# A change to a kernel

A Trainium2 kernel in raw Bass. Each change is traced through the code before it is run; then its result is given, and at the end why.

## The inputs

From the reference program:

~~~python
D_MODEL = 1024
BATCH = 1
SEQ = 1024
DEPTH = 1
CTX_LEN = 256
GRID_W = 64
D_MIX = D_MODEL
D_CONV = D_MIX // 2
D_RWKV = D_MIX - D_CONV
RWKV_HEAD = 64
RWKV_HEADS = D_RWKV // RWKV_HEAD
W_LORA = 64
A_LORA = 64
G_LORA = 128
N_DIR = 2
D_FF = ((8 * D_MODEL // 3 + 127) // 128) * 128
PROJ = 3 * D_CONV + 3 * D_RWKV + W_LORA + A_LORA + G_LORA
RMS_EPS = 1e-6
GN_EPS = 64e-5
DECAY_SCALE = math.exp(-0.5)
HEAD_DIM = 64
FOX_HEADS = 8
SB_HEADS = 4
POOL_GROUPS = 4
POOL_WINDOWS = (2, 4, 8, 16)
POOL_GROUP_DIM = 64
FOX_W = FOX_HEADS * HEAD_DIM
SB_W = SB_HEADS * HEAD_DIM
POOL_W = POOL_GROUPS * POOL_GROUP_DIM
D_MIX_2 = FOX_W + POOL_W + SB_W
Q_BLOCK = 128
EPS = 1e-6
NEG = -1e30
IN_SPLITS = (
    FOX_W, FOX_W, FOX_W, FOX_W,
    FOX_HEADS,
    POOL_W, POOL_W,
    SB_W, SB_W, SB_W, SB_W,
)
D_IN = sum(IN_SPLITS)
_drawn_inputs = setup_inputs
def setup_inputs(seed=0):
    out = dict(first_inputs(seed))
    for name, value in second_inputs(seed + 1).items():
        if name != "x":
            out[name + "_2"] = value
    return out
def setup_inputs(seed=0):
    import zlib
    import numpy as np
    out = dict(_drawn_inputs(seed))
    spreads = {}
    factors = {'ctx': 8.0,
     'c_ctx': 8.0,
     'ada_b': 3.484,
     'rw_w0': 2.736,
     'rw_w_up': 7.157,
     'rw_k_k': 8.0,
     'rw_k_a': 7.414,
     'rw_ln_g': 4.995,
     'rw_ln_b': 8.0,
     'ffn_conv_b': 8.0,
     'norm_g_2': 5.069,
     'q_norm_g_2': 8.0,
     'k_norm_g_2': 8.0,
     'pool_scale_2': 8.0}
    for name, (base, spread) in spreads.items():
        noise = np.random.default_rng([zlib.crc32(name.encode()), seed]).standard_normal(out[name].shape)
        drawn = base * np.exp(spread * noise) if base else spread * noise
        out[name] = __import__('jax').numpy.asarray(drawn.astype(out[name].dtype))
    for name, factor in factors.items():
        out[name] = (out[name] * factor).astype(out[name].dtype)
    return out
~~~

## The kernel

This version passes the check below. Parts that the changes do not touch are left out, as marked.

~~~python
import numpy as np
import concourse.bass as bass
import concourse.mybir as mybir
from contextlib import ExitStack
F32 = mybir.dt.float32
F32R = mybir.dt.float32r
BF16 = mybir.dt.bfloat16
ALU = mybir.AluOpType
ACT = mybir.ActivationFunctionType
P = 128
D = 1024
KD = D // P
SEQ, CTX = 1024, 256
TOK = CTX + SEQ
HEAD = 64
CH = 512
PAIRS = CH // P
NFF = 22
GRID_W = 64
GRID_H = SEQ // GRID_W
C = 64
# ... lines 22 to 26 left out
BANK = 512
# ... lines 28 to 36 left out
CONS = {}
# ... lines 38 to 42 left out
NCON, NKEPT = _at, CONS["tri"][0]
def bc(ap, axis, n):
    shape = list(ap.shape)
    return ap.unsqueeze(axis).broadcast_to(shape[:axis] + [n] + shape[axis:])
# ... lines 47 to 65 left out
def product(nc, out, w_hi, w_lo, x_hi, x_lo, nk, cols):
    for k in range(nk):
        for n, (w, x) in enumerate(((w_hi, x_hi), (w_hi, x_lo), (w_lo, x_hi))):
            last = nc.tensor.matmul(out, w[:, k, :], x[:, k, cols], start=(k == 0 and n == 0),
                                    stop=(k == nk - 1 and n == 2))
# ... lines 71 to 80 stand in the diff
    MODS, MODS_FIRST = 32, 14
    MOD_SLOT = [i % 6 for i in range(12)] + [i % 2 for i in range(12, MODS)]
    mod_use = lambda i: MOD_SLOT[:i + 1].count(MOD_SLOT[i])
    mod_before = lambda i: max((j for j in range(i) if MOD_SLOT[j] == MOD_SLOT[i]), default=-1)
    V0_FIRST = [("v", 0), ("v", 1), ("v", 2), ("k", 0), ("k", 1), ("k", 2), ("r", 1), ("r", 2)]
    WITH_CONV = [("cc", 1), ("v", 0), ("cx", 1), ("v", 1), ("v", 2), ("cc", 2), ("k", 0), ("cx", 2), ("k", 1), ("r", 1), ("k", 2),
                 ("cb", 1), ("r", 2), ("cb", 2)]
    MODS_BY = {("w", 1): 6, ("w", 2): 8, ("v", 0): 10, ("v", 1): 12, ("v", 2): 14, ("k", 1): 15, ("k", 2): 16}
# ... lines 89 to 95 stand in the diff
    chunk = {c: i for i, c in enumerate(CHUNKS)}
    last_chunk = {c[0:2]: i for i, c in enumerate(CHUNKS)}
    TILES = [(("w", 0), None, 0), (("g", 0), None, 1), (("v", 0), None, 2), (("k", 0), ("w", 0), 0), (("r", 0), ("g", 0), 1)]
    slot = {name: s for name, _, s in TILES}
    for _n in range(1, PAIRS + 1):
# ... lines 101 to 106 left out
        for x in ("cc", "v", "cx", "k", "r", "cb") if _n < PAIRS else ("cc", "cx", "cb"):
            name = (x, _c if x[0] == "c" else _n)
            slot[name] = slot[_old[x]]
# ... lines 110 to 116 stand in the diff
    ACT_READS += [("cc", PAIRS - 1, 1), ("cc", PAIRS - 1, 2)]
    DVE_READS = [(x, c, g) for c in range(PAIRS) for x in ("cx", "cb") for g in (1, 2)]
    act_read = {c: i + 1 for i, c in enumerate(ACT_READS)}
    dve_read = {c: i + 1 for i, c in enumerate(DVE_READS)}
    with ExitStack() as st:
# ... lines 122 to 128 stand in the diff
        xin, tmp = sb("xin", [P, KD, TOK]), sb("tmp", [P, KD, TOK])
        rstd = sb("rstd", [P, TOK])
        gain = sb("gain", [P, 2, KD])
# ... lines 132 to 137 stand in the diff
        sq = rn = rstd
        flat = xin[:].rearrange("p k c -> p (k c)")
# ... lines 140 to 144 left out
        silu_c, vec, con = t["silu_c"], t["vec"], t["con"]
        y, c_row = t["c_row"], t["c_silu"]
# ... lines 147 to 156 stand in the diff
        pre = [[t["h_spare"][:, x, :, P * i:P * (i + 1)] for i in range(2)] for x in range(2)]
        block_bank = (ps[PS_HEADS], ps[PS_NORM])
        quarter = lambda h, b: slice(HEAD * h + HEAD // 2 * b, HEAD * h + HEAD // 2 * (b + 1))
        conv_w, k_k, r_k, k_a = t["v_conv_a_w"], t["v_k_k"], t["v_r_k"], t["v_k_a"]
        cols = lambda g: slice(GROUPS[g][0], GROUPS[g][0] + GROUPS[g][1])
        seq = lambda g: slice(BANK * (g - 1), BANK * g)
        width = lambda g: GROUPS[g][1]
# ... lines 164 to 166 left out
        def _(sp):
            def load_w(name):
                i = tile_no[name]
                sp.wait_ge(sem("lo"), i)
                sp.dma_start(raw, d["w1"][i]).then_inc(sem("raw"), 16)
            def store_job(m, j):
                g, x = JOBS[j]
                at, n = GROUPS[g]
                s0 = at // C if g or x == 0 else STEPS
                sp.wait_ge(sem("made"), job(m, j))
                for to, rows in (((slice(0, P), slice(0, P)),) if x == 0 else ((slice(0, HEAD), slice(HEAD, P)), (slice(HEAD, P), slice(0, HEAD)))):
                    sp.dma_start(d["ops"][x, to, s0:s0 + n // C, m],
                                 ops[rows, j % 2, 0:n // C].rearrange("p s a c -> p s (a c)")).then_inc(sem(f"ops_stored{j % 2}"), 16)
# ... lines 180 to 182 left out
            def store_vt(m):
                sp.wait_ge(sem("vt"), m * 3 + 3)
                for c in range(2):
                    for h in range(2):
                        rows, heads = slice(C * c, C * c + C), slice(HEAD * h, HEAD * h + HEAD)
                        for s0, n in ((0, STEPS), (STEPS, NCTX)):
                            dst = d["vts"][s0:s0 + n, heads, m, :].rearrange("(j c) s v -> c s j v", c=2)[c]
                            sp.dma_start(dst, vt[rows, 0:n // 2, heads]).then_inc(sem("vt_stored"), 16)
# ... lines 191 to 193 left out
            def load_lora(m):
                if m:
# ... lines 196 to 220 stand in the diff
            load_w(("r", 0))
            load_w(("cc", 0))
            store_vt(0)
            load_w(("v", 1))
# ... lines 225 to 246 left out
            sp.wait_ge(sem("chunk"), chunk[("k", m, 0)] + 1)
            for j in range(2):
                sp.wait_ge(sem(f"ops_stored{j}"), 16 * (1 + j) * (NJ // 2 * m + 1))
            for i in range(2):
                for x in range(2):
                    slot = 2 * i if x == 0 else SLOTS - 2 - 2 * i
                    sp.dma_start(pre[x][i], d["ops"][x, :, slot:slot + 2, :, C:3 * C].rearrange("p j q z -> p (j q) z")).then_inc(sem(f"pre{x}{i}"), 16)
# ... lines 254 to 265 left out
            sp.wait_ge(sem("vt_stored"), 128 * PAIRS)
            sp.wait_ge(sem("bonus_stored"), 16 * PAIRS)
# ... lines 268 to 311 stand in the diff
                pe.wait_ge(sem("lo"), tile_no[(x, n)] + 1)
                if i >= 4:
                    old = CHUNKS[i - 4]
                    if old in act_read:
                        pe.wait_ge(sem("read_a"), act_read[old])
                    else:
                        pe.wait_ge(sem("read_d"), dve_read[old])
                product(nc, ps[i % 4][:, 0:width(g)], *weights(s), h_hi, h_lo, KD, cols(g)).then_inc(sem("chunk"), 1)
            def low_rank(m, j):
# ... lines 321 to 323 left out
                pe.wait_ge(sem("read_a"), act_read[("w", 0, 2)])
# ... lines 325 to 335 left out
            def turn_v(n, g):
                pe.wait_ge(sem("read_a"), act_read[("v", n, g)])
# ... lines 338 to 341 left out
                at, m = GROUPS[g]
# ... lines 343 to 356 left out
            def scan_blocks(x, i):
                pe.wait_ge(sem(f"pre{x}{i}"), 16)
# ... lines 359 to 361 left out
                src = pre[x][i].rearrange("p (j q) (a c) -> p j q a c", j=2, a=2)
                out = block_bank[x][:].rearrange("p (j q c) -> p j q c", j=2, q=PAIRS)
                for j in range(2):
                    for q in range(PAIRS):
                        for h in range(2):
# ... lines 367 to 376 stand in the diff
            dense("v", 0, 2)
            turn_v(0, 1)
            dense("k", 0, 0)
            turn_v(0, 2)
            dense("k", 0, 1)
            dense("k", 0, 2)
# ... lines 383 to 442 left out
        def _(act):
            A = nc.scalar.activation
            def hi(x, n):
                i = tile_no[(x, n)]
                s = slot[(x, n)]
                act.wait_ge(sem("raw"), 16 * (i + 1))
# ... lines 449 to 457 stand in the diff
                act.wait_ge(sem("chunk"), i + 1)
                return ps[i % 4][:, 0:width(g)]
            def read(x, n, g):
# ... lines 461 to 469 left out
                A({"v": v, "k": k, "r": r}[x][:, cols(g)], there(x, n, g), ACT.Copy).then_inc(sem("read_a"), 1)
            def read_cc(c, g):
# ... lines 472 to 474 left out
                A(gcc, there("cc", c, g), ACT.Copy).then_inc(sem("read_a"), 1)
            def read_vt(n, g):
                at, m = GROUPS[g]
# ... lines 478 to 481 left out
            def norm(n, g):
                act.wait_ge(sem("guarded"), n * 3 + (g + 1))
                A(rn[:, cols(g)], rn[:, cols(g)], ACT.Ln, scale=4.0 ** ROOT_SHIFT).then_inc(sem("ln"), 1)
                act.wait_ge(sem("ln"), n * 3 + (g + 1))
                A(rn[:, cols(g)], rn[:, cols(g)], ACT.Exp, scale=-0.5).then_inc(sem("norm"), 1)
            def tanhs(m, j):
# ... lines 488 to 490 left out
                act.wait_ge(sem("bias"), m + 1)
# ... lines 492 to 496 left out
            def powers(m, j):
# ... lines 498 to 502 left out
                A(cum[:, s, 0:n], cum[:, s, 0:n], ACT.Exp, scale=-DECAY_SCALE)
                A(th[:, s, 0, 0:n], th[:, s, 0, 0:n], ACT.Exp, scale=-DECAY_SCALE).then_inc(sem("powers"), 1)
                if 1 < job(m, j) <= MODS - MODS_FIRST - 1:
                    load_mod(MODS_FIRST + job(m, j))
# ... lines 507 to 561 stand in the diff
                    mods = i + 1
            hi("r", 0)
            for x, g in V0_FIRST:
# ... lines 565 to 643 left out
        def _(pool):
            TT, TS = nc.gpsimd.tensor_tensor, nc.gpsimd.tensor_scalar
            def lo(x, n):
                s = slot[(x, n)]
                pool.wait_ge(sem("hi"), tile_no[(x, n)] + 1)
                TT(weights(s)[1], raw, weights(s)[0].bitcast(F32), ALU.subtract).then_inc(sem("lo"), 1)
# ... lines 650 to 694 left out
        def _(dve):
            TT, TS, STT = nc.vector.tensor_tensor, nc.vector.tensor_scalar, nc.vector.scalar_tensor_tensor
# ... lines 697 to 707 left out
                   ALU.mult).then_inc(sem("bias"), 1)
# ... lines 709 to 712 left out
            def sums(m, j):
                if 1 < job(m, j) <= MODS - MODS_FIRST + 1:
                    modulation(MODS_FIRST + job(m, j) - 2)
                g, x = JOBS[j]
                s, n = j % 2, width(g)
                dve.wait_ge(sem("sig"), job(m, j))
                flat = [cum[:, s, 0:n], t["c_reset"][:, x, 0:n], th[:, s, 0, 0:n]]
                out, reset, data = flat if x == 0 else [a[:, ::-1] for a in flat]
                nc.vector.tensor_tensor_scan(out, reset, data, 0.0, ALU.mult, ALU.add).then_inc(sem("cum"), 1)
                TS(kd[:, s, 0:n], th[:, s, 1, 0:n], k_a[:, m:m + 1], ka1[:, m:m + 1], ALU.mult, ALU.add).then_inc(sem("km"), 1)
# ... lines 723 to 741 left out
                dve.wait_ge(sem("read_a"), act_read[("k", n, g)])
# ... lines 743 to 752 left out
            def normed(n, g):
# ... lines 754 to 757 left out
                dve.wait_ge(sem("read_a"), act_read[("r", n, 2)])
# ... lines 759 to 762 left out
            def conv_in(c, g):
# ... lines 764 to 766 left out
                dve.wait_ge(sem("read_a"), act_read[("cc", c, g)])
                dve.wait_ge(sem("chunk"), chunk[x] + 1)
                TT(u[:, 1 + BANK * (g - 1):1 + BANK * g], ps[chunk[x] % 4][:], gcc, ALU.mult).then_inc(sem("read_d"), 1)
                dve.wait_ge(sem("read_d"), dve_read[x])
                dve.sem_inc(sem("u"), 1)
            def conv_taps(c):
# ... lines 773 to 775 left out
                for tap in range(3):
# ... lines 777 to 781 left out
                    else:
                        a = STT(out=y, in0=u[:, tap:tap + SEQ], scalar=w, in1=y, op0=ALU.mult, op1=ALU.add)
                    a.then_inc(sem("conv"), 1)
                dve.wait_ge(sem("conv"), c * 3 + 3)
            def conv_out(c, g):
# ... lines 787 to 842 stand in the diff
                while done < i:
                    modulation(done)
# ... lines 845 to 907 left out
def scan(nc, d, t):
    DIRS, HEADS = range(2), range(2)
    ROWS = [slice(HEAD * h, HEAD * h + HEAD) for h in HEADS]
    BATCH = 4
# ... lines 912 to 916 left out
    with ExitStack() as st:
        sem = Sems(nc, st, "c_")
        sb = lambda n, s, dt=F32: st.enter_context(nc.sbuf_tensor("c_" + n, s, dt))
# ... lines 920 to 925 left out
        with ExitStack() as early:
            pre_ring = [[early.enter_context(nc.sbuf_tensor(f"c_pre{x}{i}", [P, 2, PAIRS, 2 * C], F32)) for i in range(2)] for x in DIRS]
# ... lines 928 to 938 left out
        pre = [[slot[:].rearrange("p j q (a c) -> p a j q c", a=2) for slot in pre_ring[x]] for x in DIRS]
# ... lines 940 to 947 left out
        half = lambda ap, w=0: ap[:, PAIRS * C * w:PAIRS * C * (w + 1)].rearrange("p (q c) -> p q c", q=PAIRS)
# ... lines 949 to 952 left out
        place = lambda x, u: u // 2 % 2 * 2 + (u % 2, 1 - u % 2)[x]
# ... lines 954 to 979 left out
        def _(sp):
# ... lines 981 to 992 left out
                done = sem(f"w1_raw{n}") if n < 3 else t["ahead"](f"w1_{n}")
# ... lines 994 to 1076 left out
        def _(pe):
# ... lines 1078 to 1098 left out
                    mm = nc.tensor.transpose(out[:, q], op_ring[x][u % 3][:, q, PAIR_BK[x]], t["c_ident"])
# ... lines 1100 to 1412 left out
def mix_up(nc, d, t):
    G = range(2)
    CONV = KD // 2
    PLAIN = 2
    ROWS = GRID_H // 2
    cols = lambda g: slice(BANK * g, BANK * (g + 1))
    UP_FIRST = [(0, 0), (1, 0), (0, 1), (1, 1)]
    with ExitStack() as st:
        sem = Sems(nc, st, "e_")
        sb = lambda n, s, dt=F32: st.enter_context(nc.sbuf_tensor("e_" + n, s, dt))
        hc, h2, x1, y = t["hc"], t["h2"], t["x"], t["y"]
        hi, lo = t["h2_hi"], t["h2_lo"]
        w1_raw, w1_hi, w1_lo = t["w1_raw"], t["w1_hi"], t["w1_lo"]
        w2_raw, w2_hi, w2_lo = t["w2_raw"], t["w2_hi"], t["w2_lo"]
        with ExitStack() as early:
            at_first = lambda n, s: early.enter_context(nc.sbuf_tensor("e_" + n, s, F32))[:]
# ... lines 1429 to 1434 left out
        with ExitStack() as norming:
            squared, total = (norming.enter_context(nc.sbuf_tensor("e_" + n, [P, 2, BANK], F32))[:] for n in ("squared", "total"))
# ... lines 1437 to 1443 left out
        gain = sb("gain", [P, KD])
# ... lines 1445 to 1451 left out
        w_hi = {A11: main_hi[:, 0], S1: main_hi[:, 1], A12: main_hi[:, 2], A22: main_hi[:, 3], S3: late_hi[:, 0], S4: late_hi[:, 1], S2: t["s2_hi"]}
        w_lo = {A11: main_lo[:, 0], S1: main_lo[:, 1], A12: main_lo[:, 2], A22: main_lo[:, 3], S3: late_lo[:, 0], S4: late_lo[:, 1], S2: t["s2_lo"]}
# ... lines 1454 to 1457 left out
        FIRST = (A11, A12, S1, A22)
# ... lines 1459 to 1487 left out
                sp.dma_start(x1[:, n], d["xT"][:, n]).then_inc(sem(f"x{n}"), 16)
# ... lines 1489 to 1571 left out
                mm.then_inc(sem("part"), 1)
# ... lines 1573 to 1582 left out
                mm.then_inc(sem("part"), 1)
            def sums(g):
                pe.wait_ge(sem("folded"), (KD - 1) * (g + 1))
                nc.tensor.matmul(means[:, cols(g)], t["c_ones"], total[:, g], start=True, stop=True).then_inc(sem("sums"), 1)
# ... lines 1587 to 1675 left out
                act.wait_ge(t["ahead"](f"w1_{n}") if n < 5 else sem(f"w1_raw{n}"), 16)
                act.wait_ge(sem("part"), 2 * (n - 3) + 2)
# ... lines 1678 to 1681 left out
            def squares(j):
                act.wait_ge(sem("centred"), j + 1)
                if j >= 2:
                    act.wait_ge(sem("p_var"), j - 1)
                A(sq[:, j % 2], y[:, j], ACT.Square).then_inc(sem("sq"), 1)
            def root(j):
                r = rstd[:, j % 2]
                act.wait_ge(sem("p_var"), j + 1)
                if j >= 2:
                    act.wait_ge(sem("yn"), j - 1)
                A(r, vars_[:], ACT.Ln, scale=1.0 / HEAD, bias=t["c_gneps"]).then_inc(sem("ln"), 1)
                act.wait_ge(sem("ln"), j + 1)
                A(r, r, ACT.Exp, scale=-0.5).then_inc(sem("root"), 1)
# ... lines 1695 to 1703 left out
                    act.wait_ge(sem("folded"), KD - 1)
                elif k >= 3:
                    act.wait_ge(sem("folded"), (KD - 1) * g + k - 2)
                A(squared[:, k % 2] if k else total[:, g], x1[:, k, cols(g)], ACT.Square).then_inc(sem("row_sq"), 1)
            def row_root(g):
                act.wait_ge(sem("sums"), g + 1)
                A(total[:, g], means[:, cols(g)], ACT.Ln, scale=1.0 / D, bias=t["c_eps"]).then_inc(sem("row_ln"), 1)
# ... lines 1711 to 1713 left out
                act.wait_ge(sem("pre"), KD * g + k + 1)
# ... lines 1715 to 1758 left out
                    act.wait_ge(sem("pre"), 2 * KD)
# ... lines 1760 to 1901 left out
            pool.wait_ge(sem("part"), 2 * KD)
# ... lines 1903 to 1907 left out
            pool.wait_ge(sem("part"), 4 * KD)
# ... lines 1909 to 1937 left out
                dve.wait_ge(sem("root"), j + 1)
# ... lines 1939 to 1948 left out
                dve.wait_ge(sem("part"), q + 1)
# ... lines 1950 to 1963 left out
                    dve.wait_ge(sem("folded"), (KD - 1) * g + k - 1)
                TT(total[:, g], total[:, g], squared[:, k % 2], ALU.add).then_inc(sem("folded"), 1)
# ... lines 1966 to 1969 left out
                    ).then_inc(sem("pre"), 1)
# ... lines 1971 to 2078 left out
            STT(out=gain[:], in0=t["mod"][:, 0, 32:40], scalar=1.0, in1=t["v_norm2_g"], op0=ALU.add, op1=ALU.mult).then_inc(sem("gain"), 1)
# ... lines 2080 to 2084 left out
            dve.wait_ge(sem("gain"), 1)
# ... lines 2086 to 2140 left out
    h_hi, h_lo, x, gain = mem["h_hi"], mem["h_lo"], t["x"], mem["gain"]
    first_hi, first_lo = ([h[0].rearrange("p k c -> p (k c)")[:, PART * P * i:PART * P * (i + 1)].rearrange("p (k c) -> p k c", c=P)
                           for i in range(2)] for h in (h_hi, h_lo))
    w_hi = [mem["w_hi"][:, i] for i in range(2)] + first_hi
    w_lo = [mem["w_lo"][:, i] for i in range(2)] + first_lo
# ... lines 2146 to 2149 left out
    ps, sums_ps = mem["ps"], mem["sums_ps"]
    cols = lambda g: slice(BANK * g, BANK * (g + 1))
    final_g = t["v_final_g"]
    squared, total = stage[0:2], stage[2:4]
    def load_w(sp, n):
        g, j, b = UNITS[n]
        sp.wait_ge(sem("w_lo0"), (n - 2) // 2 + 1) if n % 2 == 0 else sp.wait_ge(sem("w_lo1"), (n - 2) // 2 + 1)
        sp.dma_start(raw[:, n % 2], d["w_down"][j][:, PART * b:PART * (b + 1)]).then_inc(sem(f"w_raw{n % 2}"), 16)
# ... lines 2158 to 2162 left out
    grid, acc, act_g, last = t["grid"], t["conv_sum"], mem["gated"], NFF - 1
# ... lines 2164 to 2186 left out
        rows = slice(2 * n, 2 * n + 2)
        sp.dma_start(x[:, rows, cols(g)], d["x1s"][:, rows, cols(g)]).then_inc(sem(f"x_in{g}"), 16)
    def store_x3(sp, g, n):
        rows = slice(2 * n, 2 * n + 2)
# ... lines 2191 to 2247 left out
        pe.wait_ge(sem("folded"), (KD - 1) * (g + 1))
# ... lines 2249 to 2251 left out
            mm = nc.tensor.matmul(sums_ps[a], t["c_ones"], total[a], start=True, stop=True)
        mm.then_inc(sem("sums"), 1)
# ... lines 2254 to 2287 left out
        nc.scalar.activation(w_hi[w_slot(n)], raw[:, n % 2], ACT.Copy).then_inc(sem("w_hi"), 1)
    def squares(act, g, k):
        act.wait_ge(sem("added"), g * KD + k + 1)
        if k == 0:
            act.wait_ge(sem("z_lo"), 2 * ZT)
            if g:
                act.wait_ge(sem("h_lo"), KD)
        elif k >= 2:
            act.wait_ge(sem("folded"), g * (KD - 1) + k - 1)
        for a in range(2):
            mm = nc.scalar.activation((squared if k else total)[a], x[:, k, cols(g)], ACT.Square, scale=final_g[:, k:k + 1] if a else 1.0)
        mm.then_inc(sem("squares"), 1)
    def root(act, g, a):
        r = (r1, r3)[a]
        if a == 0:
            act.wait_ge(sem("sums"), g + 1)
            if g:
                act.wait_ge(sem("x3"), KD)
            nc.scalar.activation(r, sums_ps[0], ACT.Ln, scale=1.0 / D, bias=t["c_eps"]).then_inc(sem("ln0"), 1)
        else:
            act.wait_ge(sem("m"), 2 * (g + 1))
            nc.scalar.activation(r, r, ACT.Ln, scale=1.0 / D, bias=t["c_eps"]).then_inc(sem("ln1"), 1)
        act.wait_ge(sem(f"ln{a}"), g + 1)
        nc.scalar.activation(r, r, ACT.Exp, scale=-0.5).then_inc(sem(("r1", "r3")[a]), 1)
    def high(act, g, k):
        act.wait_ge(sem("h"), g * KD + k + 1)
        nc.scalar.activation(h_hi[g][:, k], stage[k % 4], ACT.Copy).then_inc(sem("h_hi"), 1)
# ... lines 2315 to 2380 left out
                pool.wait_ge(sem("w_hi"), n + 1)
                nc.gpsimd.tensor_tensor(w_lo[w_slot(n)], raw[:, n % 2], w_hi[w_slot(n)].bitcast(F32),
                                        ALU.subtract).then_inc(sem(f"w_lo{n % 2}"), 1)
    TT, STT = nc.vector.tensor_tensor, nc.vector.scalar_tensor_tensor
# ... lines 2385 to 2393 left out
        STT(out=xs, in0=bank_of(g, j), scalar=t["mod"][:, 0, 40 + j:41 + j], in1=xs, op0=ALU.mult, op1=ALU.add).then_inc(sem("added"), 1)
    def fold(dve, g, k):
        dve.wait_ge(sem("squares"), g * KD + k + 1)
        if k > 1:
            dve.wait_ge(sem("folded"), g * (KD - 1) + k - 1)
        for a in range(2):
            mm = TT(total[a], total[a], squared[a], ALU.add)
        mm.then_inc(sem("folded"), 1)
# ... lines 2402 to 2414 left out
            eng.wait_ge(sem("h_lo"), KD + k // 2 + 1 if g else k + 1)
# ... lines 2416 to 2418 left out
        STT(out=stage[k % 4], in0=x[:, k, cols(g)], scalar=gain[:, k:k + 1], in1=r3, op0=ALU.mult, op1=ALU.mult).then_inc(sem("h"), 1)
    def low(dve, g, k):
        dve.wait_ge(sem("h_hi"), g * KD + k + 1)
        TT(h_lo[g][:, k], stage[k % 4], h_hi[g][:, k].bitcast(F32), ALU.subtract).then_inc(sem("h_lo"), 1)
    def gpsimd_tail(pool):
        for k in range(1, KD, 2):
            pool.wait_ge(sem("h_hi"), KD + k + 1)
            nc.gpsimd.tensor_tensor(h_lo[1][:, k], stage[k % 4], h_hi[1][:, k].bitcast(F32), ALU.subtract).then_inc(sem("h_lo_pool"), 1)
    def x3(dve, g, k):
        STT(out=x[:, k, cols(g)], in0=x[:, k, cols(g)], scalar=final_g[:, k:k + 1], in1=r1, op0=ALU.mult, op1=ALU.mult).then_inc(sem("x3"), 1)
# ... lines 2429 to 2443 left out
        dve.wait_ge(sem("w_hi"), 2)
# ... lines 2445 to 2460 left out
        dve.wait_ge(sem("gain"), 1)
# ... lines 2462 to 2484 left out
def attention(nc, d, t):
# ... lines 2486 to 2498 left out
    tile_no = {n: w for w, n in enumerate(TILES)}
# ... lines 2500 to 2502 left out
    CHUNKS = START + [(n, g) for n in TILES[2:5] for g in range(2)]
# ... lines 2504 to 2520 left out
    with ExitStack() as st:
# ... lines 2522 to 2659 left out
            def dense(n, g):
                w, c = tile_no[n], chunk[(n, g)]
                if g == 0:
                    pe.wait_ge(sem("lo"), w + 1)
                if c == 0:
                    down["low_there"](pe, 0, KD - 1)
                out_bank = bank_free(c)
                for k in range(KD):
                    if c == 2:
                        down["low_there"](pe, 1, k)
                    for a, (ww, xx) in enumerate(((w_hi, h_hi), (w_hi, h_lo), (w_lo, h_hi))):
                        mm = nc.tensor.matmul(out_bank, ww[w % 2][:, k], xx[g][:, k], start=(k == 0 and a == 0), stop=(k == KD - 1 and a == 2))
                mm.then_inc(sem("chunk"), 1)
# ... lines 2673 to 2869 left out
            def weights(i, h):
                n, p = i // QT, i % QT
                act.wait_ge(sem(f"maxed{h}"), i + 1)
                if i:
                    act.wait_ge(sem("turned"), turned_before(i, 0))
                A(s2[:, h, 0:keys(p)], logits[:, h, 0:keys(p)], ACT.Exp, bias=mx[:, h:h + 1],
                  accum_out=den[:, i % 2, h:h + 1]).then_inc(sem(f"weights{h}"), 1)
# ... lines 2877 to 2996 left out
        def _(dve):
# ... lines 2998 to 3008 left out
            def pooled(j):
# ... lines 3010 to 3013 left out
                for h, win in enumerate(W_POOL[j]):
                    rows = head(h)
# ... lines 3016 to 3035 left out
            def squared(m, p):
# ... lines 3037 to 3045 left out
            def normed(m, p):
# ... lines 3047 to 3174 left out
def program(nc):
# ... lines 3176 to 3178 left out
    with ExitStack() as whole:
        ahead = Sems(nc, whole, "ahead_")
# ... lines 3181 to 3195 left out
        with ExitStack() as mixer:
# ... lines 3197 to 3201 left out
            with ExitStack() as st:
                t["raw_in"] = keep(st, "raw_in", [P, KD, P])
                t["c_row"] = keep(st, "c_row", [P, D])
                with nc.sbuf_tensor("h_spare", [P, 2, KD, TOK], F32) as spare:
# ... lines 3206 to 3209 left out
        with ExitStack() as rest:
            keep(rest, "line_rest", [P, 24], side="right")
            with nc.sbuf_tensor("x", [P, KD, SEQ], F32, side="right") as x:
                t["x"] = x[:]
            t["w_2"] = keep(rest, "w_2", [P, KD, SEQ], F32R, side="right")
            with ExitStack() as st:
# ... lines 3216 to 3220 left out
                with ExitStack() as up:
# ... lines 3222 to 3227 left out
                    with nc.sbuf_tensor("whole1", [P, KD, BANK], F32, side="right") as whole1:
# ... lines 3229 to 3248 left out
def kernel(**a):
# ... lines 3250 to 3272 left out
    at = 4 * CH
    ff = np.pad(w2[:, at:at + 8], ((0, 0), (0, P - 8)))
    w2 = np.concatenate([w2[:, 0:at], w2[:, at + 8:], ff], 1)
    FF = 28
# ... lines 3277 to 3283 stand in the diff
        "lora": np.concatenate([a["rw_w_up"][0], a["rw_a_up"][0]], 1).reshape(2, P, PAIRS, P).transpose(2, 1, 0, 3),
        "g_up": a["rw_g_up"][0],
        "w_out": turns(a["w_out"][0], np.arange(8).reshape(4, 2)),
# ... lines 3287 to 3298 left out
~~~

## The check

Each version is built for the chip and then run in the instruction-level simulator with its race detector on. The run must end, and the outputs must be finite and agree with the reference within bounds. A version can fail by a data race, a semaphore race, a deadlock, NaN or inf, wrong values, a read of memory that it has not written, or a refusal by the build. The simulator fills memory that was never written with NaN and refuses most reads of bytes that still belong to an earlier tile.

## Change 1, to the kernel above

~~~diff
--- before.py
+++ after.py
@@ -71,10 +71,11 @@
     return last
 def projections(nc, d, t):
     NADA = 16 * P
-    GADA = KD
     ROOT_SHIFT = 10
-    SLOTS_ADA = 3
-    K_DVE = K_ORDER = tuple(range(KD))
+    PIECES = [(1, 0), (1, 1), (2, 0)] + [(g, k - (g - 1)) for k in range(2, KD) for g in (1, 2)] + [(2, KD - 1)]
+    PIECES += [(0, k) for k in range(KD)]
+    NPIECES = len(PIECES)
+    piece = {x: i + 1 for i, x in enumerate(PIECES)}
     GROUPS = [(0, CTX), (CTX, BANK), (CTX + BANK, BANK)]
     JOBS = [(g, x) for g in range(3) for x in range(2)]
     NJ = len(JOBS)
@@ -89,7 +90,8 @@
     SUMS_AFTER = (1, 3, 5)
     VT_AFTER = [("v", 1), ("v", 2), ("k", 0)]
     LAST_CONV = [("cc", 1), ("cx", 1), ("cc", 2), ("cx", 2), ("cb", 1), ("cb", 2)]
-    CHUNKS = [("w", 0, 0), ("w", 0, 1), ("g", 0, 1), ("w", 0, 2), ("g", 0, 2)] + [(x, 0, g) for x, g in V0_FIRST]
+    FIRST = [("w", 0, 1), ("g", 0, 1), ("w", 0, 2), ("g", 0, 2), ("w", 0, 0)]
+    CHUNKS = FIRST + [(x, 0, g) for x, g in V0_FIRST]
     for _n in range(1, PAIRS):
         CHUNKS += [(x, _n - 1 if x[0] == "c" else _n, g) for x, g in WITH_CONV]
     CHUNKS += [(x, PAIRS - 1, g) for x, g in LAST_CONV]
@@ -110,7 +112,7 @@
             TILES.append((name, _old[x], slot[name]))
     tile_no = {name: i for i, (name, _, _) in enumerate(TILES)}
     before = {name: old for name, old, _ in TILES}
-    ACT_READS = [("w", 0, 0), ("w", 0, 1), ("g", 0, 1), ("w", 0, 2), ("g", 0, 2)] + [(x, 0, g) for x, g in V0_FIRST]
+    ACT_READS = FIRST + [(x, 0, g) for x, g in V0_FIRST]
     for _n in range(1, PAIRS):
         ACT_READS += [("cc", _n - 1, 1), ("v", _n, 0), ("v", _n, 1), ("v", _n, 2), ("cc", _n - 1, 2), ("k", _n, 0), ("k", _n, 1), ("r", _n, 1),
                       ("k", _n, 2), ("r", _n, 2)]
@@ -122,7 +124,7 @@
         sem = Sems(nc, st, "b_")
         sb = lambda n, s, dt=F32: st.enter_context(nc.sbuf_tensor("b_" + n, s, dt))
         raw = t["raw_in"]
-        with nc.sbuf_tensor("b_ada_in", [P, SLOTS_ADA, NADA], F32) as ada_in:
+        with nc.sbuf_tensor("b_ada_in", [P, 3, NADA], F32) as ada_in:
             pass
         wpool = sb("wpool", [P, 3, 2, KD, P], F32R)
         weights = lambda s: (wpool[:, (s + 2) % 3, 0], wpool[:, (s + 2) % 3, 1])
@@ -132,6 +134,7 @@
         acc = sb("acc", [P, 6])
         bias = sb("bias", [P, 4])
         ka1 = sb("ka1", [P, PAIRS])
+        gain_of_bias = sb("gain_of_bias", [P, KD])
         r, k, v, kk, wa = (tmp[:, i] for i in range(5))
         vt = tmp[:, 5].rearrange("p (j c) -> p j c", c=P)
         rkk, u = tmp[:, 6, 0:SEQ], tmp[:, 7, 0:SEQ + 2]
@@ -147,10 +150,17 @@
         adaw = [t["mod_stage"][:, s] for s in range(2)] + [flat[:, D * s:D * (s + 1)] for s in range(4)]
         ps = [st.enter_context(nc.psum_tensor(f"b_ps{n}", [P, BANK], F32)) for n in range(8)]
         PS_HEADS, PS_W, PS_A, PS_NORM = 4, 5, 6, 7
-        modps = ps[3][:, 0:32].rearrange("p (j b c) -> p c b j", j=4, b=4)
-        rowps = ps[4]
-        mod_rows = t["h_spare"][:, 1, KD - 1, CTX + BANK:TOK]
-        row_picks = t["c_ident"].rearrange("p (b z) -> p b z", z=32)[:, :, 0:2]
+        rowps = [ps[4][:, 2 * P * i:2 * P * (i + 1)] for i in range(2)]
+        mod_rows = [t["h_spare"][:, 1, KD - 1, CTX + BANK + 2 * P * i:CTX + BANK + 2 * P * (i + 1)] for i in range(2)]
+        mod_cols = ps[5][:, 0:4 * KD].rearrange("p (k s c) -> p k s c", s=2, c=2)
+        sums_ps = [ps[6], ps[6], ps[7]]
+        flat_tmp = tmp[:].rearrange("p k c -> p (k c)")
+        squared = [flat_tmp[:, 8 * 2 * BANK:8 * 2 * BANK + KD * CTX].rearrange("p (k c) -> p k c", c=CTX)]
+        squared += [flat_tmp[:, KD * BANK * g:KD * BANK * (g + 1)].rearrange("p (k c) -> p k c", c=BANK) for g in range(2)]
+        staged = t["mod_stage"].rearrange("p s c -> p (s c)")
+        ada_place = [staged, ada_in[:, 1], flat_tmp[:, 0:NADA], flat_tmp[:, NADA:2 * NADA], flat_tmp[:, 2 * NADA:3 * NADA],
+                     staged, ada_in[:, 1], flat_tmp[:, 3 * NADA:4 * NADA]]
+        ada_cols = [place.rearrange("p (i z) -> p i z", z=2 * P) for place in ada_place]
         NORM_BANK = (PS_NORM, PS_NORM, PS_HEADS)
         BONUS_BANK = (PS_NORM, PS_HEADS)
         h_hi, h_lo = t["h_hi"], t["h_lo"]
@@ -196,25 +206,32 @@
                     sp.wait_ge(sem("p_lora"), m * NJ)
                 sp.dma_start(lora, d["lora"][m]).then_inc(sem("lora"), 16)
             sp.dma_start(vec, d["vecs"]).then_inc(sem("vecs"), 16)
-            def load_ada(i):
-                if i >= SLOTS_ADA:
-                    sp.wait_ge(sem(f"ada_used{i % SLOTS_ADA}"), i // SLOTS_ADA)
-                sp.dma_start(ada_in[:, i % SLOTS_ADA], d["ada"][i]).then_inc(sem(f"ada_in{i % SLOTS_ADA}"), 16)
-            load_ada(0)
+            def load_ada(k):
+                if k in (2, 3):
+                    sp.wait_ge(sem("sumsq"), 1)
+                elif k in (4, 7):
+                    sp.wait_ge(sem("sumsq"), 2)
+                elif k in (5, 6):
+                    sp.wait_ge(sem("ada_used"), k - 4)
+                sp.dma_start(ada_place[k], d["ada"][k]).then_inc(sem(f"ada_in{k}"), 16)
+            for g in (1, 2):
+                for part in range(2):
+                    rows = slice(4 * part, 4 * part + 4)
+                    sp.dma_start(xin[:, rows, cols(g)], d["xT"][:, rows, seq(g)]).then_inc(sem(f"x{g}{part}"), 16)
             sp.dma_start(xin[:, :, 0:CTX], d["ctxT"]).then_inc(sem("x0"), 16)
             sp.dma_start(con, d["consts"][:, 0:NKEPT]).then_inc(sem("consts"), 16)
-            sp.dma_start(t["con_mixer"], d["consts"][:, NKEPT:NCON]).then_inc(sem("consts"), 16)
-            for g in (1, 2):
-                load_ada(g)
-                sp.dma_start(xin[:, :, cols(g)], d["xT"][:, :, seq(g)]).then_inc(sem(f"x{g}"), 16)
-            load_ada(3)
+            load_ada(0)
             load_w(("w", 0))
-            for i in range(4, GADA):
-                load_ada(i)
+            for kt in range(1, 4):
+                load_ada(kt)
+            load_w(("g", 0))
+            for kt in range(4, KD):
+                load_ada(kt)
             sp.dma_start(c_row, d["c_in"].broadcast_to([P, D])).then_inc(sem("c_in"), 16)
-            for x in "gvk":
+            sp.dma_start(t["con_mixer"], d["consts"][:, NKEPT:NCON]).then_inc(sem("con_mixer"), 16)
+            for x in "vk":
                 load_w((x, 0))
-            sp.wait_ge(sem("h_lo"), 3 * len(K_DVE))
+            sp.wait_ge(sem("h_lo"), NPIECES)
             load_lora(0)
             sp.wait_ge(sem("read_a"), act_read[("g", 0, 2)])
             sp.dma_start(d["sgs"], sq[:, 0:SEQ]).then_inc(sem("sg_stored"), 16)
@@ -268,44 +285,49 @@
             sp.wait_ge(sem("conv_stored"), 16 * PAIRS)
         @block.tensor
         def _(pe):
-            def sums(g):
-                pe.wait_ge(sem("folded"), 2 * g + 2)
+            def sums(n, g):
+                pe.wait_ge(sem("folded"), 2 * n + 2)
+                if n == 0:
+                    pe.wait_ge(sem("consts"), 16)
+                elif g == 0:
+                    pe.wait_ge(sem("log"), 1)
                 for kt in range(2):
-                    mm = nc.tensor.matmul(ps[g][:, 0:width(g)], t["c_ones"], tmp[:, kt, cols(g)], start=kt == 0, stop=kt == 1)
+                    mm = nc.tensor.matmul(sums_ps[g][:, 0:width(g)], t["c_ones"], squared[g][:, kt], start=kt == 0, stop=kt == 1)
                 mm.then_inc(sem("sumsq"), 1)
-            def modulations():
-                pe.wait_ge(sem("silu_c"), 1)
-                pe.wait_ge(sem("rows_clear"), 1)
-                for i in range(GADA):
-                    pe.wait_ge(sem(f"ada_in{i % SLOTS_ADA}"), 16 * (i // SLOTS_ADA + 1))
+            def modulated(k):
+                if k == 0:
+                    pe.wait_ge(sem("silu_c"), 1)
+                    pe.wait_ge(sem("rows_clear"), 1)
+                elif k >= 2:
+                    pe.wait_ge(sem("mod_rows"), k - 1)
+                pe.wait_ge(sem(f"ada_in{k}"), 16)
+                for half in range(2):
                     for b in range(4):
-                        mm = nc.tensor.matmul(rowps[32 * b:32 * b + 2], silu_c[:, i, :], ada_in[:, i % SLOTS_ADA, BANK * b:BANK * (b + 1)],
-                                              start=(i == 0), stop=(i == KD - 1))
-                    mm.then_inc(sem(f"ada_used{i % SLOTS_ADA}"), 1)
-                    if i in SUMS_AFTER:
-                        if i == SUMS_AFTER[0]:
-                            pe.wait_ge(sem("consts"), 32)
-                        sums(SUMS_AFTER.index(i))
-                pe.wait_ge(sem("mod_rows"), 1)
-                for j in range(4):
-                    mm = nc.tensor.matmul(ps[3][:, 8 * j:8 * (j + 1)], mod_rows[:, P * j:P * (j + 1)], row_picks, start=True, stop=True)
+                        i = 4 * half + b
+                        mm = nc.tensor.matmul(rowps[k % 2][32 * b:32 * b + 2], silu_c[:, i, :], ada_cols[k][:, i], start=half == 0,
+                                              stop=half == 1)
+                mm.then_inc(sem("ada_used"), 1)
+            def picked(k):
+                pe.wait_ge(sem("mod_rows"), k + 1)
+                for x in range(2):
+                    for b in range(4):
+                        mm = nc.tensor.matmul(mod_cols[:, k, x], mod_rows[k % 2][:, P * x:P * (x + 1)], t["c_ident"][:, 32 * b:32 * b + 2],
+                                              start=b == 0, stop=b == 3)
                 mm.then_inc(sem("mod_cols"), 1)
-            def first_dense(names, g):
-                for x in names:
-                    pe.wait_ge(sem("lo"), tile_no[(x, 0)] + 1)
+            def first_dense(g, k):
+                pe.wait_ge(sem("h_lo"), piece[(g, k)])
+                for x in "wg" if g else "w":
                     i = chunk[(x, 0, g)]
-                    if i >= 4:
-                        pe.wait_ge(sem("read_a"), act_read[CHUNKS[i - 4]])
-                for k in K_ORDER:
-                    pe.wait_ge(sem("h_lo"), KD * g + k + 1)
-                    for x in names:
-                        w_hi, w_lo = weights(slot[(x, 0)])
-                        out = ps[chunk[(x, 0, g)] % 4][:, 0:width(g)]
-                        for n, (w, h) in enumerate(((w_hi, h_hi), (w_hi, h_lo), (w_lo, h_hi))):
-                            mm = nc.tensor.matmul(out, w[:, k, :], h[:, k, cols(g)], start=(k == K_ORDER[0] and n == 0),
-                                                  stop=(k == K_ORDER[-1] and n == 2))
-                        if k == K_ORDER[-1]:
-                            mm.then_inc(sem("chunk"), 1)
+                    if k == 0:
+                        pe.wait_ge(sem("lo"), tile_no[(x, 0)] + 1)
+                        if i >= 4:
+                            pe.wait_ge(sem("read_a"), act_read[CHUNKS[i - 4]])
+                    w_hi, w_lo = weights(slot[(x, 0)])
+                    out = ps[i % 4][:, 0:width(g)]
+                    for n, (w, h) in enumerate(((w_hi, h_hi), (w_hi, h_lo), (w_lo, h_hi))):
+                        mm = nc.tensor.matmul(out, w[:, k, :], h[:, k, cols(g)], start=(k == 0 and n == 0), stop=(k == KD - 1 and n == 2))
+                    if k == KD - 1:
+                        mm.then_inc(sem("chunk"), 1)
             def dense(x, n, g):
                 i = chunk[(x, n, g)]
                 s = slot[(x, n)]
@@ -367,10 +389,20 @@
                             rows, of = slice(HEAD * h, HEAD * (h + 1)), slice(HEAD * (h ^ x), HEAD * ((h ^ x) + 1))
                             mm = nc.tensor.matmul(out[rows, j, q], src[of, j, q, 1], src[of, j, q, 0], start=True, stop=True)
                 mm.then_inc(sem(f"p_blocks{x}"), 1)
-            modulations()
-            first_dense("w", 0)
-            for g in (1, 2):
-                first_dense("wg", g)
+            sums(0, 1)
+            modulated(0)
+            sums(1, 2)
+            picked(0)
+            modulated(1)
+            sums(2, 0)
+            picked(1)
+            for g, kt in PIECES:
+                ahead = kt + 2 if g == 1 and kt + 2 < KD else None
+                if ahead:
+                    modulated(ahead)
+                first_dense(g, kt)
+                if ahead:
+                    picked(ahead)
             dense("v", 0, 0)
             dense("v", 0, 1)
             turn_v(0, 0)
@@ -449,9 +481,8 @@
                 old = before[(x, n)]
                 if old:
                     act.wait_ge(sem("chunk"), last_chunk[old] + 1)
-                else:
-                    at = GADA - SLOTS_ADA + s
-                    act.wait_ge(sem(f"ada_used{at % SLOTS_ADA}"), at // SLOTS_ADA + 1)
+                elif x == "v":
+                    act.wait_ge(sem("ada_used"), 7)
                 A(weights(s)[0], raw, ACT.Copy).then_inc(sem("hi"), 1)
             def there(x, n, g):
                 i = chunk[(x, n, g)]
@@ -507,55 +538,78 @@
             def load_mod(i):
                 if i >= 6:
                     act.wait_ge(sem("mod_used"), mod_before(i) + 1)
+                elif i == 0:
+                    act.wait_ge(sem("ada_used"), 6)
                 elif i == 2:
-                    act.wait_ge(sem("h_lo"), 3 * len(K_DVE))
+                    act.wait_ge(sem("h_lo"), NPIECES)
                 nc.scalar.dma_start(adaw[MOD_SLOT[i]], d["ada_rows"][i]).then_inc(sem(f"ada{MOD_SLOT[i]}"), 16)
-            def inputs_hi(g):
-                act.wait_ge(sem("gain"), 1)
-                act.wait_ge(sem("normed"), g + 1)
+            def rows_kept(k):
+                act.wait_ge(sem("ada_used"), k + 1)
+                if k >= 2:
+                    act.wait_ge(sem("mod_cols"), k - 1)
+                A(mod_rows[k % 2], rowps[k % 2], ACT.Copy).then_inc(sem("mod_rows"), 1)
+            def gains(k):
+                act.wait_ge(sem("mod_cols"), k + 1)
+                if k == 0:
+                    act.wait_ge(sem("gain_of_bias"), 1)
+                A(t["mod"][:, :, k], mod_cols[:, k, 0], ACT.Identity, bias=t["v_ada_b"][:, k:k + 1])
+                A(gain[:, :, k], mod_cols[:, k, 1], ACT.Identity, scale=t["v_norm1_g"][:, k:k + 1],
+                  bias=gain_of_bias[:, k:k + 1]).then_inc(sem("gain"), 1)
+            def input_high(g, k):
+                act.wait_ge(sem("pre"), piece[(g, k)])
                 c = 1 if g == 0 else 0
-                for kt in range(KD):
-                    A(h_hi[:, kt, cols(g)], tmp[:, kt, cols(g)], ACT.Identity, scale=gain[:, c, kt:kt + 1],
-                      bias=t["mod"][:, c, kt:kt + 1]).then_inc(sem("h_hi"), 1)
+                A(h_hi[:, k, cols(g)], xin[:, k, cols(g)], ACT.Identity, bias=t["mod"][:, c, k:k + 1]).then_inc(sem("h_hi"), 1)
+            def squares(g, part):
+                rows = slice(4 * part, 4 * part + 4) if g else slice(0, KD)
+                act.wait_ge(sem(f"x{g}{part}" if g else "x0"), 16)
+                A(squared[g][:, rows], xin[:, rows, cols(g)], ACT.Square).then_inc(sem("squares"), 1)
+            def root_log(n, g):
+                act.wait_ge(sem("sumsq"), n + 1)
+                A(rstd[:, cols(g)], sums_ps[g][:, 0:width(g)], ACT.Ln, scale=1.0 / D, bias=t["c_eps"]).then_inc(sem("log"), 1)
+            def root(n, g):
+                act.wait_ge(sem("log"), n + 1)
+                A(rstd[:, cols(g)], rstd[:, cols(g)], ACT.Exp, scale=-0.5).then_inc(sem("rstd"), 1)
             act.wait_ge(sem("vecs"), 16)
             A(silu_c, t["v_cc"].rearrange("p (k c) -> p k c", c=2), ACT.Silu).then_inc(sem("silu_c"), 1)
-            def squares(g):
-                act.wait_ge(sem(f"x{g}"), 16)
-                A(tmp[:, :, cols(g)], xin[:, :, cols(g)], ACT.Square).then_inc(sem("squares"), 1)
-            def roots(g):
-                act.wait_ge(sem("sumsq"), g + 1)
-                A(rstd[:, cols(g)], ps[g][:, 0:width(g)], ACT.Ln, scale=1.0 / D, bias=t["c_eps"]).then_inc(sem("log"), 1)
-                act.wait_ge(sem("log"), g + 1)
-                A(rstd[:, cols(g)], rstd[:, cols(g)], ACT.Exp, scale=-0.5).then_inc(sem("rstd"), 1)
-            squares(0)
-            squares(1)
+            for g in (1, 2):
+                for part in range(2):
+                    squares(g, part)
             act.wait_ge(sem("eps"), 2)
-            roots(0)
-            squares(2)
-            roots(1)
-            roots(2)
+            root_log(0, 1)
+            root(0, 1)
+            squares(0, 0)
+            rows_kept(0)
             hi("w", 0)
-            last = GADA - 1
-            act.wait_ge(sem(f"ada_used{last % SLOTS_ADA}"), last // SLOTS_ADA + 1)
-            A(mod_rows, rowps[:], ACT.Copy).then_inc(sem("mod_rows"), 1)
-            for i in range(2):
-                load_mod(i)
-            inputs_hi(0)
-            hi("g", 0)
-            inputs_hi(1)
-            inputs_hi(2)
+            gains(0)
+            root_log(1, 2)
+            rows_kept(1)
+            root_log(2, 0)
+            root(1, 2)
+            gains(1)
+            root(2, 0)
+            for n, (g, kt) in enumerate(PIECES):
+                input_high(g, kt)
+                if g == 1 and kt + 2 < KD:
+                    rows_kept(kt + 2)
+                if n and PIECES[n - 1][0] == 1 and PIECES[n - 1][1] + 2 < KD:
+                    gains(PIECES[n - 1][1] + 2)
+                if (g, kt) == (1, 3):
+                    hi("g", 0)
+                if (g, kt) == (2, 6):
+                    for i in range(2):
+                        load_mod(i)
             act.wait_ge(sem("c_in"), 16)
             A(c_row, c_row, ACT.Silu).then_inc(sem("c_row"), 1)
             hi("v", 0)
             mods = 2
-            for x, g in (("w", 0), ("w", 1), ("g", 1), ("w", 2), ("g", 2)):
+            for x, _, g in FIRST:
                 src = there(x, 0, g)
                 if x == "w":
                     A(wa[0:C, cols(g)], src[0:C], ACT.Tanh)
                     A(wa[C:P, cols(g)], src[C:P], ACT.Copy).then_inc(sem("read_a"), 1)
                 else:
                     A(sq[:, seq(g)], src, ACT.Sigmoid).then_inc(sem("read_a"), 1)
-                if (x, g) == ("w", 2):
+                if (x, g) == ("w", 0):
                     hi("k", 0)
                 for i in range(mods, MODS_BY.get((x, g), mods)):
                     load_mod(i)
@@ -787,56 +841,45 @@
                 x = ("cb", c, g)
                 dve.wait_ge(sem("chunk"), chunk[x] + 1)
                 TT(y[:, seq(g)], ps[chunk[x] % 4][:], y[:, seq(g)], ALU.mult).then_inc(sem("read_d"), 1)
-            def folded(g):
-                dve.wait_ge(sem("squares"), g + 1)
-                TT(tmp[:, 0:4, cols(g)], tmp[:, 0:4, cols(g)], tmp[:, 4:8, cols(g)], ALU.add).then_inc(sem("folded"), 1)
-                dve.wait_ge(sem("folded"), 2 * g + 1)
-                TT(tmp[:, 0:2, cols(g)], tmp[:, 0:2, cols(g)], tmp[:, 2:4, cols(g)], ALU.add).then_inc(sem("folded"), 1)
-            def inputs_normed(g):
-                dve.wait_ge(sem("rstd"), g + 1)
-                dve.wait_ge(sem("folded"), 2 * g + 2)
-                TT(tmp[:, :, cols(g)], xin[:, :, cols(g)], bc(rstd[:, cols(g)], 1, KD), ALU.mult).then_inc(sem("normed"), 1)
-            def gains():
-                dve.wait_ge(sem("mod_cols"), 1)
-                for c in range(2):
-                    TT(t["mod"][:, c, 0:16].rearrange("p (b j) -> p b j", b=4), modps[:, c],
-                       t["v_ada_b"][:, 0:16].rearrange("p (b j) -> p b j", b=4), ALU.add).then_inc(sem("mod"), 1)
-                dve.wait_ge(sem("mod"), 2)
-                for c in range(2):
-                    a = STT(out=gain[:, c], in0=t["mod"][:, c, 8:16], scalar=1.0, in1=t["v_norm1_g"], op0=ALU.add, op1=ALU.mult)
-                a.then_inc(sem("gain"), 1)
-                dve.wait_ge(sem("gain"), 1)
-                dve.wait_ge(sem("normed"), 3)
-            def inputs(g):
+            def folded(n, g):
+                dve.wait_ge(sem("squares"), (0, 2, 4)[g] if g else 5)
+                TT(squared[g][:, 0:4], squared[g][:, 0:4], squared[g][:, 4:8], ALU.add).then_inc(sem("folded"), 1)
+                dve.wait_ge(sem("folded"), 2 * n + 1)
+                TT(squared[g][:, 0:2], squared[g][:, 0:2], squared[g][:, 2:4], ALU.add).then_inc(sem("folded"), 1)
+            def input_pre(g, k):
                 c = 1 if g == 0 else 0
-                for kt in range(KD + 1):
-                    if kt < KD:
-                        TS(xin[:, kt, cols(g)], tmp[:, kt, cols(g)], gain[:, c, kt:kt + 1], t["mod"][:, c, kt:kt + 1], ALU.mult,
-                           ALU.add).then_inc(sem("full"), 1)
-                    if kt - 1 in K_DVE:
-                        dve.wait_ge(sem("h_hi"), KD * g + kt)
-                        dve.wait_ge(sem("full"), KD * g + kt)
-                        TT(h_lo[:, kt - 1, cols(g)], xin[:, kt - 1, cols(g)], h_hi[:, kt - 1, cols(g)].bitcast(F32),
-                           ALU.subtract).then_inc(sem("h_lo"), 1)
+                dve.wait_ge(sem("gain"), k + 1)
+                if k == 0:
+                    dve.wait_ge(sem("rstd"), (3, 1, 2)[g])
+                STT(out=xin[:, k, cols(g)], in0=xin[:, k, cols(g)], scalar=gain[:, c, k:k + 1], in1=rstd[:, cols(g)], op0=ALU.mult,
+                    op1=ALU.mult).then_inc(sem("pre"), 1)
+            def input_low(g, k):
+                c = 1 if g == 0 else 0
+                dve.wait_ge(sem("h_hi"), piece[(g, k)])
+                STT(out=h_lo[:, k, cols(g)], in0=xin[:, k, cols(g)], scalar=t["mod"][:, c, k:k + 1], in1=h_hi[:, k, cols(g)].bitcast(F32),
+                    op0=ALU.add, op1=ALU.subtract).then_inc(sem("h_lo"), 1)
             nc.vector.memset(t["c_eps"], RMS_EPS).then_inc(sem("eps"), 1)
             nc.vector.memset(t["c_gneps"], GN_EPS).then_inc(sem("eps"), 1)
-            nc.vector.memset(rowps[:], 0.0).then_inc(sem("rows_clear"), 1)
-            folded(0)
-            folded(1)
-            inputs_normed(0)
-            folded(2)
-            inputs_normed(1)
-            inputs_normed(2)
-            gains()
-            for g in range(3):
-                inputs(g)
+            nc.vector.memset(ps[4][:], 0.0).then_inc(sem("rows_clear"), 1)
+            dve.wait_ge(sem("vecs"), 16)
+            STT(out=gain_of_bias[:], in0=t["v_ada_b"][:, KD:2 * KD], scalar=1.0, in1=t["v_norm1_g"], op0=ALU.add,
+                op1=ALU.mult).then_inc(sem("gain_of_bias"), 1)
+            folded(0, 1)
+            folded(1, 2)
+            folded(2, 0)
+            input_pre(*PIECES[0])
+            for n in range(NPIECES):
+                if n + 1 < NPIECES:
+                    input_pre(*PIECES[n + 1])
+                input_low(*PIECES[n])
             TS(ka1[:], k_a, -1.0, 1.0, ALU.mult, ALU.add).then_inc(sem("ka1"), 1)
-            dve.wait_ge(sem("h_hi"), 3 * KD)
+            dve.wait_ge(sem("h_hi"), NPIECES)
             nc.vector.memset(r[:, 0:CTX], 0.0).then_inc(sem("ka1"), 1)
             nc.vector.memset(u[:, 0:1], 0.0).then_inc(sem("ka1"), 1)
             nc.vector.memset(u[:, SEQ + 1:SEQ + 2], 0.0).then_inc(sem("ka1"), 1)
             dve.wait_ge(sem("ka1"), 4)
             dve.wait_ge(sem("c_row"), 1)
+            dve.wait_ge(sem("con_mixer"), 16)
             biases(0)
             done = 0
             for g, i in ((0, MODS_FIRST - 2), (1, MODS_FIRST - 1), (2, MODS_FIRST)):
@@ -3277,7 +3320,7 @@
     given = {
         "vecs": np.concatenate([vec[n] for n in VECS], 1), "consts": constants(),
         "xT": featmajor(a["x"][0]), "ctxT": featmajor(a["ctx"][0]),
-        "ada": a["ada_w"][0][:, 0:2 * D].reshape(KD, P, 2 * D),
+        "ada": a["ada_w"][0][:, 0:2 * D].reshape(KD, P, 2, KD, P).transpose(3, 1, 0, 2, 4).reshape(KD, P, 2 * D),
         "ada_rows": a["ada_w"][0].T[2 * D:].reshape(32, P, D), "c_in": a["c"],
         "w1": np.ascontiguousarray(tiles(w_in)[np.array([24, 25, 20, 16, 12] + [n for j in range(1, PAIRS) for n in
                                                         (3 + j, 20 + j, 7 + j, 16 + j, 12 + j, j - 1)] + [7, 11, 3])]),
~~~

### Trace

Step 1. The hunks in order.
- 71: drops `GADA`, `SLOTS_ADA` and `K_ORDER`; adds `PIECES`, `NPIECES` and `piece`.
- 89 and 110: `FIRST` puts ("w",0,0) last among the first five chunks, for `CHUNKS` and `ACT_READS`.
- 122 and 132: the `b_ada_in` shape is unchanged in value; `gain_of_bias` [P, 8] is added.
- 147: two `rowps` halves in ps[4], `mod_rows` halves, `mod_cols` in ps[5], `sums_ps` in ps[6] and ps[7], `squared` and `ada_place` over `tmp`, `mod_stage` and `ada_in`.
- 196: SP load order and waits; new semaphores x10..x21, ada_in3..7, con_mixer.
- 268 and 367: PE `sums`, `modulated`, `picked`, `first_dense`, and their interleaving.
- 449 and 507: ACT `hi` waits, `rows_kept`, `gains`, `input_high`, roots, and the place of `hi("g", 0)`.
- 787: DVE folds, `input_pre`, `input_low`.
- 3277: the `ada` layout is transposed.

Step 2. `PIECES` by hand: (1,0), (1,1), (2,0), (1,2), (2,1), (1,3), (2,2), ..., (1,7), (2,6), (2,7), then (0,0)..(0,7). The length is 3 + 12 + 1 + 8 = 24. `piece` is one-based, so (1,0) is 1, (1,1) is 2 and (1,3) is 6. `CHUNKS` gives w1=0, g1=1, w2=2, g2=3, w0=4.

Step 3. Does the new `ada` layout agree with its reader? Tile k is [p, i, x, z], 8*2*128 = 2048 columns, and `ada_cols` splits it as i by 256. `modulated` sums i = b and 4+b into rows 32b and 32b+1. `picked` sums over the four b with columns 32b:32b+2 of the identity. The remaining rows are zero from `memset(ps[4][:], 0.0)`, for which `rows_clear` is awaited. The arithmetic holds.

Step 4. Are the staging buffers reused safely? `squared[1]` is flat_tmp 0:4096, `squared[2]` 4096:8192, `squared[0]` 8192:10240, which exactly fills `tmp` (8*1280). Tiles 2 and 3 land in 0:4096 after sumsq 1; tiles 4 and 7 land in 4096:8192 after sumsq 2. Tiles 5 and 6 wait for ada_used 1 and 2, which mean tiles 0 and 1 were read. The v weights use wpool[:, 1], the bytes of ada_in[:, 1], and `act.wait_ge(sem("ada_used"), 7)` covers tile 6. `load_mod(0)` waits for ada_used 6, past tile 5.

Step 5. The sums prologue. `folded` on DVE waits for squares 2, 4, 5 in the order in which ACT makes them. `sums(2, 0)` reuses ps[6] after log 1, that is, after `root_log(0, 1)` has read it. `sums(1, 2)` writes ps[7]. PE then reaches `picked(0)`, which needs `rows_kept(0)`; ACT issues it after `squares(0, 0)`. `hi("w", 0)` needs only raw 16. `gains(0)` needs mod_cols 1. The prologue runs through to `gains(1)`, `root(2, 0)` and `picked(1)`.

Step 6. First trip of the PE loop, piece (1,0). `ahead` is 2, so `modulated(2)` waits for mod_rows 1 and ada_in2; both arrive, and ada_used becomes 3. Then comes `first_dense(1, 0)`. The wait `h_lo >= 1` is met: `input_pre(1,0)` needs gain 1, and `input_high` and `input_low` follow. At x = "w", k = 0 needs lo 1, which `hi("w", 0)` supplies through Pool. At x = "g", k = 0 executes `pe.wait_ge(sem("lo"), tile_no[(x, 0)] + 1)` with tile_no 1, so it requires lo >= 2.

Who makes lo reach 2? Pool's `lo` increments it after `pool.wait_ge(sem("hi"), tile_no[(x, n)] + 1)`, so hi must be 2. The printed ACT code increments "hi" once for `hi("w", 0)` and next in `hi("g", 0)`, under `if (g, kt) == (1, 3)`. That is ACT loop index 5.

Step 7. Can ACT reach index 5 while PE stands there? At n = 0, `input_high(1,0)` and `rows_kept(2)` run: ada_used 3 is present, and mod_cols 1 as well. At n = 1, `input_high(1,1)` needs pre 2, which needs gain 2; `gains(1)` supplied it. Then `rows_kept(3)` executes `act.wait_ge(sem("ada_used"), 4)`. The fourth increment comes from `modulated(3)`, which PE issues on its second trip, after `first_dense(1, 0)` and `picked(2)`. PE is still inside `first_dense(1, 0)`.

The circle is: PE waits for lo 2; Pool waits for hi 2; ACT must pass `rows_kept(3)` to issue `hi("g", 0)`; that waits for ada_used 4 from PE. Input_high(1,2) would also need gain 3 from `picked(2)`, behind the same PE wait.

Step 8. Does something break the circle? SP's `load_w(("g", 0))` needs lo 1 and only fills `raw`; it does not increment "hi". The skipped Pool lines cannot supply lo 2 through `lo` without hi 2. ACT executes its queue in program order, and an engine's wait holds what follows it, so neither stream jumps ahead; the Trainium skill gives TensorE only a pull-ahead of weight loads, with matmuls in program order. No schedule avoids the cycle.

Step 9. The group reorder, had it been reached. w0 uses bank 0 after act_read ("w",0,1) = 1, and ACT reads that chunk after all 24 `input_high`. The sigmoid of g1 overwrites rstd 0:512, including the group 0 columns, but ACT has by then waited for pre 24. That ordering closes.

Step 10. The ps[5] bank. `gains(k)` reads it on ACT while `picked(k+1)` writes it on PE. For k = 0 and 1, `gains` precedes `rows_kept(k+1)` on ACT, and `picked(k+1)` waits for that. For k = 2, ACT issues `rows_kept(3)` at n = 1 before `gains(2)`, and `picked(3)` awaits only mod_rows 4. The Trainium skill's page on PSUM says that two engines on one bank and quadrant collide even at disjoint columns. This is a second suspicion, but `picked(3)` lies behind the stuck wait of step 6. The later `gains(3)` (n = 2) precedes `rows_kept(4)` (n = 3), so that pair is ordered.

Step 11. The `mod_rows` bytes in `h_spare` index 1, row 7, columns 768:1280 would be overwritten if `h_lo` aliases them. The line that sets `h_lo` is left out. `input_low(2, 7)` follows `input_high(2, 7)`, which ACT issues at n = 15, after `gains(7)` at n = 10, so every `picked` is done by then.

Step 12. Weighing. The cycle of steps 6 and 7 is certain on every schedule and comes on the first trip of the PE loop. The bank overlap of step 10 is only possible and sits behind it. The forecast is a hang, with PE on lo, Pool on hi and ACT on ada_used.

Verdict before the run: it deadlocks (chance of passing: 3 in 100).

### Result

The version deadlocked.

~~~text
DeadlockException: Deadlock detected!
simulate(): machine quiescent with 61 timeline(s) still parked — deadlock:
  core 0 I-2391: parked on SemWait { wait: SyncWait { sync_type: semaphore, id: 115, ant_name: Some("b_ada_used"), wait_mode: sem_ge_imm, wait_value: Some(4), wait_reg: None }, receive_overhead_ns: 4 }
  core 0 I-3094: parked on SemWait { wait: SyncWait { sync_type: semaphore, id: 162, ant_name: Some("b_hi"), wait_mode: sem_ge_imm, wait_value: Some(2), wait_reg: None }, receive_overhead_ns: 35 }
  core 0 I-332: parked on SemWait { wait: SyncWait { sync_type: semaphore, id: 108, ant_name: Some("b_lo"), wait_mode: sem_ge_imm, wait_value: Some(2), wait_reg: None }, receive_overhead_ns: 29 }
[cut]
~~~

## Trying a fix

Steps 6 and 7 found this circle: b_lo at 2 is the PE wait, b_hi at 2 Pool, b_ada_used at 4 `rows_kept(3)`; the rest is cut. The repair tried here issues `hi("g", 0)` before that wait, and `gains(2)` before `rows_kept(3)` for step 10's bank.

~~~diff
--- before.py
+++ after.py
@@ -590,9 +590,9 @@
             for n, (g, kt) in enumerate(PIECES):
                 input_high(g, kt)
+                if n and PIECES[n - 1][0] == 1 and PIECES[n - 1][1] + 2 < KD:
+                    gains(PIECES[n - 1][1] + 2)
                 if g == 1 and kt + 2 < KD:
                     rows_kept(kt + 2)
-                if n and PIECES[n - 1][0] == 1 and PIECES[n - 1][1] + 2 < KD:
-                    gains(PIECES[n - 1][1] + 2)
-                if (g, kt) == (1, 3):
+                if (g, kt) == (1, 0):
                     hi("g", 0)
                 if (g, kt) == (2, 6):
~~~

After `rows_kept(2)`, `hi("g", 0)` needs only raw 32; its load waits for sumsq 1 and lo 1, both supplied earlier. Its weight slot holds no live `ada` tile. `gains(2)` then waits for `picked(2)`, which the freed PE reaches before `modulated(3)`, so the swap adds no circle. Only n = 1 has both calls. The remaining risk is a race among the aliased buffers or in left-out lines that relied on the old order of group 0; none is visible. Chance of passing: 80 in 100.

The patched version passed the check.

The run confirms that the circle is gone. The swap of `gains(2)` and `rows_kept(3)` was not run alone, and nothing was run on a chip. The patch cures the fault and keeps the interleaving, but the pieces after `(1, 0)` now follow `hi("g", 0)` and its load. `hi("g", 0)` could also stand before the loop. "b_lo at 2 is the PE wait" is too sure: SP's `load_w(("v", 0))` waits for the same count.

## Why change 1 failed

The circle stands in the printed code. Each engine stops at an unmet wait and holds what follows it, so a circle of waits never ends.

In the earlier kernel `first_dense("wg", g)` also needed the g weights, but `modulations()` had ended by then, and ACT issued `hi("g", 0)` before `inputs_hi(1)`.

A chip would hang too: the Trainium skill's page on debugging hangs lists unsatisfiable semaphore waits as a cause.

The trace in hindsight. The forecast of a hang was right. Steps 6 and 7 decided it, and both hold.

Step 11 is conditional on the left-out `h_lo` line.

The failing run leaves step 10 open, since `picked(3)` lies behind the stuck wait. The patched version puts `gains(2)` before `rows_kept(3)`, so `picked(3)`, which waits for `mod_rows` 4, comes after that read of the bank. Its pass does not tell whether the check would have reported the old order.

To carry over. When per-tile work is interleaved across in-order engines, follow each wait to the place at which its producer is issued on the other engine, and check that nothing on the way to that producer needs what the waiter issues only after the wait, in the same trip or a later one.
